# A change to a kernel

A Trainium2 kernel in Tile. Each change is traced through the code before it is run; then its result is given, and at the end why.

## The inputs

From the reference program:

~~~python
D_MODEL = 2048
BATCH = 1
SEQ = 256
DEPTH = 2
MOBA_WIDTH = D_MODEL // 2
MOBA_HEAD_DIM = 64
MOBA_HEADS = MOBA_WIDTH // MOBA_HEAD_DIM
MOBA_BLOCK = 256
MOBA_TOPK = 3
MOBA_Q_CHUNK = 16
ROPE_THETA = 500000.0
ROPE_DIM = MOBA_HEAD_DIM // 4
GMLP_WIDTH = D_MODEL - MOBA_WIDTH
GMLP_CHUNK = 128
GMLP_GROUP_DIM = 128
GMLP_GROUPS = GMLP_WIDTH // GMLP_GROUP_DIM
GMLP_LN_EPS = 1e-5
EVEN_IN_WIDTH = 3 * MOBA_WIDTH + 2 * GMLP_WIDTH
RWKV_HEAD_DIM = 64
RWKV_HEADS = D_MODEL // RWKV_HEAD_DIM
DECAY_LORA = 96
AAA_LORA = 96
MV_LORA = 64
GATE_LORA = 256
RWKV_GN_EPS = 64e-5
D_FF = ((8 * D_MODEL // 3 + 255) // 256) * 256
CONV_WIDTH = 3
NORM_EPS = 1e-6
N_EVEN = (DEPTH + 1) // 2
N_ODD = DEPTH // 2
N_VRES = max(N_ODD - 1, 0)
kernel_name = 'hybrid_moba_gmlp_rwkv7_convffn'
_first_inputs = setup_inputs
_narrow_inputs = setup_inputs
~~~

The reference program's inputs, by name, type and shape:

~~~text
x: float32 [1, 256, 2048]
mix_norm_g: float32 [2, 2048]
ffn_norm_g: float32 [2, 2048]
final_norm_g: float32 [2048]
even_w_in: float32 [1, 2048, 5120]
even_w_out: float32 [1, 2048, 2048]
sgu_ln_g: float32 [1, 1024]
sgu_ln_b: float32 [1, 1024]
sgu_w: float32 [1, 8, 128, 128]
sgu_b: float32 [1, 8, 128]
rwkv_mu: float32 [1, 6, 2048]
rwkv_w_rkv: float32 [1, 3, 2048, 2048]
rwkv_w_o: float32 [1, 2048, 2048]
rwkv_w0: float32 [1, 2048]
rwkv_w1: float32 [1, 2048, 96]
rwkv_w2: float32 [1, 96, 2048]
rwkv_a0: float32 [1, 2048]
rwkv_a1: float32 [1, 2048, 96]
rwkv_a2: float32 [1, 96, 2048]
rwkv_g1: float32 [1, 2048, 256]
rwkv_g2: float32 [1, 256, 2048]
rwkv_k_k: float32 [1, 2048]
rwkv_k_a: float32 [1, 2048]
rwkv_r_k: float32 [1, 2048]
rwkv_gn_g: float32 [1, 2048]
rwkv_gn_b: float32 [1, 2048]
rwkv_v0: float32 [0, 2048]
rwkv_v1: float32 [0, 2048, 64]
rwkv_v2: float32 [0, 64, 2048]
ffn_w_up: float32 [2, 2048, 11264]
ffn_conv_w: float32 [2, 3, 5632]
ffn_conv_b: float32 [2, 5632]
ffn_w_down: float32 [2, 5632, 2048]
~~~

## The kernel

This version passes the check below. Parts that the changes do not touch are left out, as marked.

~~~python
import math
from contextlib import ExitStack
import numpy as np
import concourse.bass as bass
import concourse.tile as tile
from concourse import bass_utils, bacc, mybir
from concourse._compat import with_exitstack
F32 = mybir.dt.float32
F32R = mybir.dt.float32r
AF = mybir.ActivationFunctionType
ALU = mybir.AluOpType
AX = mybir.AxisListType
PSUM = bass.MemoryType.PSUM
P = 128
D = 2048
S = 256
KT = D // P
# ... lines 18 to 21 left out
def _vec_layout():
    off = 0
    for name, n in (("mix0", 16), ("ffn0", 16), ("mix1", 16), ("ffn1", 16), ("fin", 16),
                    ("mu", 96), ("w0", 16), ("a0", 16), ("kk", 16), ("ka", 16), ("rk", 16),
                    ("gnb", 16), ("cw0", 132), ("cb0", 44), ("cw1", 132), ("cb1", 44)):
        VEC[name] = off
# ... lines 28 to 38 stand in the diff
    def __init__(self, ctx, tc, a):
        self.ctx, self.tc, self.nc, self.a = ctx, tc, tc.nc, a
        nc = self.nc
        self.const = ctx.enter_context(tc.tile_pool(name="const", bufs=1))
        self.xpool = ctx.enter_context(tc.tile_pool(name="xpool", bufs=1))
        self.wpool = ctx.enter_context(tc.tile_pool(name="wpool", bufs=1))
        self.spool = ctx.enter_context(tc.tile_pool(name="spool", bufs=1))
        self.open_psum()
        self.x2 = [self.xpool.tile([P, 2, S], F32, name=f"x{k}") for k in range(KT // 2)]
        self.x = [self.x2[k // 2][:, k % 2] for k in range(KT)]
        self.vec = self.const.tile([P, NVEC], F32, name="vec")
        nc.sync.dma_start(self.vec[:, 0:16], a["vec"][:, 0:16])
# ... lines 51 to 56 stand in the diff
        self.psum = self.ctx.enter_context(ExitStack())
        self.pd = self.psum.enter_context(self.tc.tile_pool(name="pd", bufs=3, space=PSUM))
        self.pa = self.psum.enter_context(self.tc.tile_pool(name="pa", bufs=2, space=PSUM))
    def v(self, name, i=0, n=1):
        o = VEC[name] + i
        return self.vec[:, o:o + n]
    def load_w(self, src, n, np_=P):
        nc = self.nc
        raw = self.wpool.tile([P, 1024], F32, name="w_raw", bufs=4)
        nc.sync.dma_start(raw[:np_, :n], src)
        hi = self.wpool.tile([P, 1024], F32R, name="w_hi", bufs=3)
        lo = self.wpool.tile([P, 1024], F32R, name="w_lo", bufs=3)
# ... lines 69 to 113 stand in the diff
        self.nacc = None
        self.nxc = []
        self.npool, self.ntag = pool, tag
    def norm_square(self, k):
        nc = self.nc
        sq = self.spool.tile([P, S], F32, name="sq", bufs=2)
        nc.scalar.activation(sq, self.x[k], AF.Square)
        if k == KT - 1:
# ... lines 122 to 128 stand in the diff
        nc = self.nc
        x, g = self.x[k], self.v(self.ng, k)
# ... lines 131 to 141 left out
        self.norm_square(k)
        self.norm_gain(k)
# ... lines 144 to 150 stand in the diff
        ps = self.pa.tile([P, 512], F32, name="pa")
        for t in range(2):
            ts_ = slice(t * P, (t + 1) * P)
# ... lines 154 to 166 stand in the diff
        hi, lo = t[:, 0:S], t[:, S:2 * S]
        if len(src.shape) == 3:
            hi, lo = (z.rearrange("p (c t) -> p c t", c=2) for z in (hi, lo))
        nc.scalar.copy(hi, src)
# ... lines 171 to 178 stand in the diff
        for i in (k, k + 1):
            self.norm_gain(i)
    def even(self, xcp, ypool, ytag):
        nc, a = self.nc, self.a
        yc = [ypool.tile([P, 2 * S], F32R, name=ytag) for _ in range(KT)]
# ... lines 184 to 207 stand in the diff
                                         scale=self.rcol[:, t:t + 1])
                    st = ev.tile([P, 4, 6], F32, name="st", bufs=2)
                    mv = ev.tile([P, 4, 2], F32, name="mv", bufs=2)
                    rs = ev.tile([P, 4], F32, name="rs", bufs=2)
# ... lines 212 to 215 left out
                    for g in range(4):
                        nc.vector.tensor_scalar(gv[:, g], gv[:, g], mv[:, g, 0:1], rs[:, g:g + 1],
                                                op0=ALU.subtract, op1=ALU.mult)
                    gf = gv.rearrange("p a b -> p (a b)")
# ... lines 220 to 229 stand in the diff
                    nc.tensor.matmul(pm[:, c * P:(c + 1) * P], vn[:, c, g * P:(g + 1) * P], wm[:, g],
                                     start=True, stop=True)
                mx = ev.tile([P, 2, P], F32, name="mx", bufs=2)
# ... lines 233 to 236 left out
            vt = ev.tile([P, 2, 1024], F32, name="vt")
            for b in range(2):
                ps = self.dense_b(a["w_evb"][2 + b], xc)
                for t in range(2):
# ... lines 241 to 269 stand in the diff
        for h in range(2):
            sc = self.pa.tile([P, 512], F32, name="sc", bufs=2)
            nc.tensor.matmul(sc[:, 0:128], q[hs[h], 0:128], k[hs[h], 0:128], start=True, stop=True)
            nc.tensor.matmul(sc[:, 128:384], q[hs[h], 128:256], k[hs[h], :], start=True, stop=True)
            e = ev.tile([P, 384], F32, name="e", bufs=2)
            nc.vector.scalar_tensor_tensor(e, sc[:, 0:384], 0.125, cc("amask", 384),
                                           op0=ALU.mult, op1=ALU.add)
            mx = ev.tile([P, 4], F32, name="smx", bufs=2)
            for t, r in cols:
                nc.vector.tensor_reduce(mx[:, t:t + 1], e[:, r], axis=AX.X, op=ALU.max)
            nc.vector.tensor_scalar_mul(mx[:, 0:2], mx[:, 0:2], -1.0)
            for t, r in cols:
                nc.scalar.activation(e[:, r], e[:, r], AF.Exp, bias=mx[:, t:t + 1],
                                     accum_out=mx[:, 2 + t:3 + t])
            es.append(e)
            mxs.append(mx)
            yield
        for e, mx in zip(es, mxs):
            rc = ev.tile([P, 2], F32, name="src", bufs=2)
            nc.vector.reciprocal(rc, mx[:, 2:4])
            for t, r in cols:
                nc.vector.tensor_scalar_mul(e[:, r], e[:, r], rc[:, t:t + 1])
            pt = self.pa.tile([P, 512], F32, name="sc", bufs=2)
            for i in range(3):
                nc.tensor.transpose(pt[:, i * P:(i + 1) * P], e[:, i * P:(i + 1) * P], self.ident)
            pT = ev.tile([P, 384], F32, name="pT", bufs=2)
            nc.scalar.copy(pT, pt[:, 0:384])
            pTs.append(pT)
            yield
        po = self.pa.tile([P, 512], F32, name="pa")
        for h in range(2):
            vs = slice(p * P + 64 * h, p * P + 64 * h + 64)
            nc.tensor.matmul(po[hs[h], 0:256], vt[:, 0, vs], pTs[h][:, 0:256], start=True, stop=False)
            nc.tensor.matmul(po[hs[h], 128:256], vt[:, 1, vs], pTs[h][:, 256:384], start=False, stop=True)
        yield
        self.split(yc[p], po[:, 0:S])
    def ffn(self, l, xc):
        nc, a = self.nc, self.a
        hc = []
        with self.tc.tile_pool(name=f"ffn{l}", bufs=1) as fp:
            for j in range(FT):
# ... lines 311 to 317 stand in the diff
                for i in (1, 2):
                    nc.vector.scalar_tensor_tensor(cv, gt[:, i:i + S], self.v(f"cw{l}", i * FT + j), cv,
                                                   op0=ALU.mult, op1=ALU.add)
                ou, = self.dense_a(a[f"w_up{l}"][2 * j + 1], xc)
# ... lines 322 to 328 stand in the diff
                hc.append(t)
            self.norm_begin("fin" if l else "mix1", self.xcp if l else None, "xc")
            self.residual(a[f"w_dn{l}"], hc)
            self.norm_end()
# ... lines 333 to 341 stand in the diff
            rp = es.enter_context(tc.tile_pool(name="rw", bufs=1))
            mp = es.enter_context(tc.tile_pool(name="rwm", bufs=16))
# ... lines 344 to 346 left out
            hv = rp.tile([P, 4, 16], F32, name="hv")
            nc.vector.tensor_scalar_mul(hv[:, 0], self.v("w0", 0, 16), 0.5)
# ... lines 349 to 358 stand in the diff
            with tc.tile_pool(name="rwh", bufs=1) as hp:
# ... lines 360 to 419 stand in the diff
                yc = []
                def part(p0, p1):
                    for p in range(p0, p1):
                        t = mp.tile([P, 2 * S], F32R, name="mx")
                        self.split(t, vt[:, :, p * P:(p + 1) * P])
# ... lines 425 to 433 stand in the diff
                    inp = self.pair_in(i, sp, w) if i < 16 else iter(())
                    if i == 16:
                        part(0, KO)
# ... lines 437 to 444 stand in the diff
            self.residual(a["w_o1b"], yc[KO:], 2)
            return self.norm_end()
    def bank(self, tag, bufs):
        return self.pq.tile([P, 512], F32, name=tag, bufs=bufs)
    def mm3(self, o, wh, wl, t, start, stop):
        xh, xl = t[:, 0:S], t[:, S:2 * S]
# ... lines 451 to 454 left out
    def pair_in(self, p, sp, w):
        nc, a, cc, hv = self.nc, self.a, self.cc, self.hv
        mm, tt, act = nc.tensor.matmul, nc.vector.tensor_tensor, nc.scalar.activation
        c4 = lambda t: t.rearrange("p (c t) -> p c t", c=4)
        wh, wl = self.load_w(a["w_l2"][p, :, 0:2 * P], 2 * P)
        pz = self.bank("pf", 2)
# ... lines 461 to 467 stand in the diff
        th = sp.tile([P, 4, 65], F32, name="th")
        nc.gpsimd.memset(th[:, :, 0:1], 0.0)
        act(th[:, :, 1:65], c4(pz[:, 0:S]), AF.Tanh, scale=0.5, bias=hv[:, 0, p:p + 1])
        ta = sp.tile([P, S], F32, name="ta", bufs=2)
        act(ta, pz[:, S:2 * S], AF.Tanh, scale=0.5, bias=hv[:, 1, p:p + 1])
        nc.vector.tensor_scalar_add(th[:, :, 1:65], th[:, :, 1:65], 1.0)
        cs = sp.tile([P, 4, 65], F32, name="cs")
        flat = lambda t: t.rearrange("p c t -> p (c t)")
        nc.vector.tensor_tensor_scan(flat(cs), cc("rst", 260), flat(th), 0.0, op0=ALU.mult, op1=ALU.add)
        tt(th, cs, cs[:, :, 32:33].to_broadcast([P, 4, 65]), op=ALU.subtract)
        yield
        E = sp.tile([P, 4, 65], F32, name="E", bufs=2)
        Ei = sp.tile([P, 4, 65], F32, name="Ei", bufs=2)
        act(flat(E), flat(th), AF.Exp, scale=-DEC)
        act(flat(Ei), flat(th), AF.Exp, scale=DEC)
        fs = sp.tile([P, 3], F32, name="fs", bufs=3)
        tt(fs, E[:, 0:3, 64], Ei[:, 1:4, 0], op=ALU.mult)
        kp = sp.tile([P, S], F32, name="kp", bufs=2)
        nc.vector.tensor_scalar(kp, ta, hv[:, 2, p:p + 1], hv[:, 3, p:p + 1], op0=ALU.mult, op1=ALU.add)
        nc.vector.tensor_scalar(ta, ta, 0.5, 0.5, op0=ALU.mult, op1=ALU.add)
        yield
# ... lines 489 to 518 stand in the diff
        mm, tt = nc.tensor.matmul, nc.vector.tensor_tensor
        hs = [slice(0, 64), slice(64, 128)]
        c2 = lambda t: t.rearrange("p (c t) -> p c t", c=2)
        c4 = lambda t: t.rearrange("p (c t) -> p c t", c=4)
        d = w[p]
        Ei, E, kk, ar = d["Ei"], d["E"], d["kk"], d["ar"]
# ... lines 525 to 557 stand in the diff
        tm = sp.tile([P, 3, P], F32, name="tm", bufs=2)
        nc.scalar.copy(tm.rearrange("p a t -> p (a t)"), pt[:, 0:384])
        yield
        X = sp.tile([P, 4, 32], F32, name="X")
# ... lines 562 to 568 stand in the diff
        tt(Z, Z, cc("eye", 32).unsqueeze(1).to_broadcast([P, 4, 32]), op=ALU.add)
        nc.vector.transpose(flat(X), flat(Z))
# ... lines 571 to 591 left out
            nc.gpsimd.tensor_mul(Z6[:, :, j], Z, cc("par", 1, j).unsqueeze(2).to_broadcast([P, 4, 32]))
        py = self.bank("pi", 1)
# ... lines 594 to 607 left out
        d.update(AQ=AQ, tm=tm, Z=Z6.rearrange("p i two n -> p i (two n)"))
    def pair_out(self, p, sp, w):
        nc, a, cc = self.nc, self.a, self.cc
        mm, tt = nc.tensor.matmul, nc.vector.tensor_tensor
        hs = [slice(0, 64), slice(64, 128)]
        c2 = lambda t: t.rearrange("p (c t) -> p c t", c=2)
        d, vt = w[p], w["vt"]
        ar, AQ, tm, Z, fs, bo = (d[n] for n in ("ar", "AQ", "tm", "Z", "fs", "bo"))
        gng = sp.tile([P, P], F32, name="gng", bufs=2)
        nc.sync.dma_start(gng, a["gn_g"][:, p * P:(p + 1) * P].to_broadcast([P, P]))
        pc = slice(p * P, (p + 1) * P)
# ... lines 619 to 645 stand in the diff
                sn = sp.tile([P, 64], F32, name="sr", bufs=2)
# ... lines 647 to 652 left out
                st3 = sp.tile([P, 2, 64], F32, name="st", bufs=2)
                nc.vector.scalar_tensor_tensor(st3, sr.unsqueeze(1).to_broadcast([P, 2, 64]), fs[:, c:c + 1],
# ... lines 655 to 683 stand in the diff
        pg = self.bank("pc", 2)
        for i in range(2):
            self.mm3(pg[:, 0:S], wh[:, i * P:(i + 1) * P], wl[:, i * P:(i + 1) * P], w["sg"][i], i == 0, i == 1)
        g = sp.tile([P, S], F32, name="g")
        nc.scalar.copy(g, pg[:, 0:S])
        for c in range(2):
            nc.tensor.transpose(pg[:, S + c * P:S + (c + 1) * P], on2[:, c], self.ident)
        nc.vector.scalar_tensor_tensor(vt[:, :, pc], c2(pg[:, S:2 * S]), self.v("gnb", p), c2(g),
# ... lines 692 to 703 stand in the diff
        e = min(live, key=lambda t: (t[2] + 0.5) / t[1])
        e[2] += 1
        if next(e[0], live) is live:
            live.remove(e)
@with_exitstack
def tile_trunk(ctx: ExitStack, tc: tile.TileContext, a: dict, out):
    t = Trunk(ctx, tc, a)
    nc = t.nc
    with tc.tile_pool(name="xc", bufs=16) as xcp:
        t.xcp = xcp
        with tc.tile_pool(name="ye", bufs=16) as yp:
# ... lines 715 to 719 left out
        xc = t.rwkv(xcp)
        t.ffn(1, xc)
        t.final(out)
def _pack_a(w):
    k, m = w.shape
    return np.ascontiguousarray(
        w.reshape(k // P, P, m // P, P).transpose(2, 1, 0, 3).reshape(m // P, P, k))
# ... lines 727 to 730 left out
def _col(v):
    return np.asarray(v).reshape(-1, P).T
def _consts():
# ... lines 734 to 764 stand in the diff
    o = CSR["eye"]
# ... lines 766 to 775 left out
def layout(x, mix_norm_g, ffn_norm_g, final_norm_g, even_w_in, even_w_out, sgu_ln_g, sgu_ln_b, sgu_w,
# ... lines 777 to 782 left out
    mg, fg, mu = n(mix_norm_g), n(ffn_norm_g), n(rwkv_mu)[0]
# ... lines 784 to 789 left out
    a["vec"] = np.ascontiguousarray(np.concatenate(cols, axis=1))
# ... lines 791 to 797 stand in the diff
    a["w_out0"] = _pack_a(np.concatenate([wo[1024:], wo[:1024]]))
    a["sgu_wT"] = np.ascontiguousarray(n(sgu_w)[0].transpose(2, 0, 1))
# ... lines 800 to 836 left out
~~~

## The check

Each version is built for the chip and then run in the instruction-level simulator with its race detector on. The run must end, and the outputs must be finite and agree with the reference within bounds. A version can fail by a data race, a semaphore race, a deadlock, NaN or inf, wrong values, a read of memory that it has not written, or a refusal by the build. The simulator fills memory that was never written with NaN and refuses most reads of bytes that still belong to an earlier tile. Tile gives a tile its slot at its first write; tiles of one tag take their slots in the order in which the code first writes them, while other ready work may be reordered; a deadlock over slots is found when the kernel is built. The race detector takes semaphore waits and drains, with what follows from them, as order. Queue order serves between TensorE's matmuls and transposes, except in the row-tile case below; on another engine it does not order a compute instruction's write after an earlier compute instruction's read, whatever the distance. It also counts as data races, when nothing orders them, two engines on one PSUM bank and 32-partition quadrant, reads included; two matmuls from different row tiles of one tiling mode into one bank and quadrant; and two Pool instructions in which different Q7 cores both read or both write the same 16 partitions, the cores being counted from each operand's start partition. A wait on an engine's compute instruction covers its earlier compute instructions. Most reads of SBUF or PSUM bytes last written under another tensor's name are refused, padding included.

## Change 1, to the kernel above

~~~diff
--- before.py
+++ after.py
@@ -28,11 +28,11 @@
         off += n
     return off
 NVEC = _vec_layout()
-CST = {"ident": 0, "rot": 128, "cos": 256, "sin": 512, "amask": 768, "tril": 1152}
-NCST = 1152 + 128
+CST = {"ident": 0, "cos": 128, "sin": 384, "amask": 640, "tril": 1024}
+NCST = 1024 + 128
 LEVELS = (2, 4, 8, 16)
-CSR = {"aq": 0, "m1": 128, "eye": 160, "lev": 192, "par": 256, "sel": 258, "rst": 260}
-NCSR = 260 + 4 * 65
+CSR = {"aq": 0, "m1": 256, "eye": 288, "lev": 320, "par": 384, "sel": 386, "rst": 388}
+NCSR = 388 + 4 * 65
 DEC = math.exp(-0.5) / 2
 KO = 12
 class Trunk:
@@ -51,6 +51,8 @@
         self.ident = self.const.tile([P, 128], F32, name="ident")
         self.mean_col = self.const.tile([P, 1], F32, name="mean_col")
         nc.gpsimd.memset(self.mean_col, 1.0 / D)
+        warm = self.spool.tile([P, 1], F32, name="warm")
+        nc.scalar.activation(warm, self.mean_col, AF.Gelu)
         self.mhalf = self.const.tile([P, 16], F32, name="mhalf")
         nc.gpsimd.memset(self.mhalf, -0.5)
     def open_psum(self):
@@ -69,45 +71,64 @@
         nc.scalar.copy(hi[:np_, :n], raw[:np_, :n])
         nc.vector.tensor_sub(lo[:np_, :n], raw[:np_, :n], hi[:np_, :n])
         return hi, lo
-    def dense_ag(self, src, xc, ps, mw=P, sub=None):
+    def dense_ag(self, src, xc, ps, mw=P, sub=None, n=None):
         nc = self.nc
-        n = len(xc)
+        n = n or len(xc)
         w = mw * len(ps)
         step = 1024 // w
         for k0 in range(0, n, step):
             kn = min(step, n - k0)
             hi, lo = self.load_w(src[:, k0 * w:(k0 + kn) * w], kn * w)
             for k in range(k0, k0 + kn):
-                xh, xl = xc[k][:, 0:S], xc[k][:, S:2 * S]
                 for i, o in enumerate(ps):
                     j = (k - k0) * w + i * mw
                     h, l = hi[:, j:j + mw], lo[:, j:j + mw]
-                    nc.tensor.matmul(o, h, xh, start=k == 0, stop=False)
-                    nc.tensor.matmul(o, h, xl, start=False, stop=False)
-                    nc.tensor.matmul(o, l, xh, start=False, stop=k == n - 1)
+                    xh, xl = xc[k][:, 0:S], xc[k][:, S:2 * S]
+                    if o.shape[-1] == S:
+                        nc.tensor.matmul(o, h, xh, start=k == 0, stop=False)
+                        nc.tensor.matmul(o, h, xl, start=False, stop=False)
+                        nc.tensor.matmul(o, l, xh, start=False, stop=k == n - 1)
+                        continue
+                    if k < n - 1:
+                        nc.tensor.matmul(o, h, xc[k], start=k == 0, stop=False)
+                    nc.tensor.matmul(o[:, 0:S], l, xh, start=False, stop=False)
+                    if k == n - 1:
+                        nc.tensor.matmul(o, h, xc[k], start=False, stop=True)
                 if sub and (k + 1) % sub == 0:
                     yield
-    def dense_a(self, src, xc, mw=P, ms=1):
-        ps = [self.pd.tile([P, 512], F32, name="ps")[:mw, 0:S] for _ in range(ms)]
+    def dense_a(self, src, xc, mw=P, ms=1, two=True):
+        ps = [self.pd.tile([P, 512], F32, name="ps")[:mw, 0:S * (1 + two)] for _ in range(ms)]
         for _ in self.dense_ag(src, xc, ps, mw):
             pass
         return ps
-    def dense_b(self, src, xc, pre=lambda k: None):
+    def fold(self, out, o):
+        t = self.spool.tile([P, S], F32, name="half", bufs=2)[:o.shape[0]]
+        self.nc.scalar.copy(t, o[:, S:2 * S])
+        self.nc.vector.tensor_add(out, o[:, 0:S], t)
+    def accumulate(self, m, o):
+        for h in range(0, o.shape[-1], S):
+            self.nc.vector.tensor_add(self.x[m], o[:, h:h + S], self.x[m])
+    def dense_bg(self, src, xc, ps, pre=lambda k: None, one=0):
         nc = self.nc
         n = KT
-        ps = [self.pd.tile([P, 512], F32, name="ps") for _ in range(2)]
         for k0 in range(0, n, 2):
             pre(k0)
-            hi, lo = self.load_w(src[:, k0 * 512:(k0 + 2) * 512], 1024)
+            cut = 1 if k0 < one else 2
+            ws = [self.load_w(src[:, k * 512:(k + cut) * 512], 512 * cut) for k in range(k0, k0 + 2, cut)]
             for k in (k0, k0 + 1):
-                j = (k - k0) * 512
-                h, l = hi[:, j:j + 512], lo[:, j:j + 512]
+                j = (k - k0) % cut * 512
+                h, l = (z[:, j:j + 512] for z in ws[(k - k0) // cut])
                 for t in range(2):
                     xh = xc[k][:, t * P:(t + 1) * P]
                     xl = xc[k][:, S + t * P:S + (t + 1) * P]
                     nc.tensor.matmul(ps[t], xh, h, start=k == 0, stop=False)
                     nc.tensor.matmul(ps[t], xh, l, start=False, stop=False)
                     nc.tensor.matmul(ps[t], xl, h, start=False, stop=k == n - 1)
+            yield
+    def dense_b(self, src, xc, pre=lambda k: None, one=0):
+        ps = [self.pd.tile([P, 512], F32, name="ps") for _ in range(2)]
+        for _ in self.dense_bg(src, xc, ps, pre, one):
+            pass
         return ps
     def norm_begin(self, g, pool, tag):
         self.ng = g
@@ -122,7 +143,7 @@
             self.nlast = sq
         elif k == 0:
             self.nacc = self.spool.tile([P, S], F32, name="sqacc")
-            nc.gpsimd.tensor_copy(self.nacc, sq)
+            nc.gpsimd.tensor_scalar_add(self.nacc, sq, KT * 1e-6)
         else:
             nc.gpsimd.tensor_add(self.nacc, self.nacc, sq)
     def norm_gain(self, k):
@@ -144,7 +165,7 @@
     def rsqrt_cols(self, out, src, eps):
         t = self.spool.tile([P, 16], F32, name="rs_tmp", bufs=2)
         n = out.shape[-1]
-        self.nc.vector.tensor_scalar_add(t[:, :n], src, eps)
+        self.nc.gpsimd.tensor_scalar_add(t[:, :n], src, eps)
         self.nc.gpsimd.tensor_tensor(out, t[:, :n], self.mhalf[:, :n], op=ALU.pow)
     def norm_end(self):
         nc = self.nc
@@ -154,13 +175,14 @@
             nc.tensor.matmul(ps[:, t:t + 1], self.nacc[:, ts_], self.mean_col, start=True, stop=False)
             nc.tensor.matmul(ps[:, t:t + 1], self.nlast[:, ts_], self.mean_col, start=False, stop=True)
         self.rcol = self.spool.tile([P, 2], F32, name="rcol", bufs=2)
-        self.rsqrt_cols(self.rcol, ps[:, 0:2], 1e-6)
+        nc.gpsimd.tensor_tensor(self.rcol, ps[:, 0:2], self.mhalf[:, 0:2], op=ALU.pow)
         self.rb = self.spool.tile([P, S], F32, name="rb", bufs=1)
         pb = self.pa.tile([P, 512], F32, name="pa")
         for t in range(2):
             nc.tensor.matmul(pb[:, t * P:(t + 1) * P], self.rcol[:, t:t + 1].to_broadcast([P, P]),
                              self.ident, start=True, stop=True)
         nc.scalar.copy(self.rb, pb[:, 0:S])
+        self.pb = pb[:, 0:S]
         return self.nxc
     def split(self, t, src):
         nc = self.nc
@@ -171,8 +193,8 @@
         nc.vector.tensor_sub(lo, src, hi)
     def residual(self, w, xc, ms=1):
         for m in range(0, KT, ms):
-            for i, o in enumerate(self.dense_a(w[m // ms], xc, ms=ms)):
-                self.nc.vector.tensor_add(self.x[m + i], o, self.x[m + i])
+            for i, o in enumerate(self.dense_a(w[m // ms], xc, ms=ms, two=len(xc) >= KT and m < KT - 1)):
+                self.accumulate(m + i, o)
                 self.norm_feed(m + i)
     def first(self, k):
         self.nc.sync.dma_start(self.x2[k // 2], self.a["xT"][k // 2])
@@ -184,24 +206,33 @@
         with self.tc.tile_pool(name="even", bufs=1) as ev:
             self.norm_begin("mix0", xcp, "xc")
             xc = self.nxc
-            ps0 = self.dense_b(a["w_evb"][0], xc, self.first)
+            ps0 = self.dense_b(a["w_evb"][0], xc, self.first, 2)
             for k in range(KT):
                 self.norm_square(k)
             nc.sync.dma_start(self.ident, a["cst"][:, 0:128])
+            lnb = ev.tile([P, 3, 1024], F32, name="lnb")
             c2 = ev.tile([P, NCST - 128], F32, name="cst2")
-            nc.sync.dma_start(c2, a["cst"][:, 128:NCST])
             wsT = ev.tile([P, 8, P], F32, name="wsT")
-            nc.sync.dma_start(wsT, a["sgu_wT"])
-            lnb = ev.tile([P, 3, 1024], F32, name="lnb")
-            nc.sync.dma_start(lnb, a["sgu_vec"].to_broadcast([P, 3, 1024]))
-            nc.sync.dma_start(self.vec[:, 16:NVEC], a["vec"][:, 16:NVEC])
             cc = lambda n, w: c2[:, CST[n] - 128:CST[n] - 128 + w]
+            def gains(b):
+                cs = slice(512 * b, 512 * b + 512)
+                nc.sync.dma_start(lnb[:, 0:2, cs], a["sgu_vec"][:, 0:2, cs].to_broadcast([P, 2, 512]))
+            gains(0)
+            def consts(k):
+                if k == 6:
+                    gains(1)
+                elif k == 8:
+                    nc.sync.dma_start(lnb[:, 2], a["sgu_vec"][:, 2].to_broadcast([P, 1024]))
+                elif k == 10:
+                    nc.sync.dma_start(wsT, a["sgu_wT"])
+                elif k == 12:
+                    nc.sync.dma_start(c2, a["cst"][:, 128:NCST])
+                elif k == 14:
+                    nc.sync.dma_start(self.vec[:, 16:NVEC], a["vec"][:, 16:NVEC])
             self.norm_end()
-            wm = ev.tile([P, 8, P], F32, name="wm")
-            nc.vector.tensor_mul(wm, wsT, cc("tril", P).unsqueeze(1).to_broadcast([P, 8, P]))
             vn = ev.tile([P, 2, 1024], F32, name="vn")
             for b in range(2):
-                ps = ps0 if b == 0 else self.dense_b(a["w_evb"][b], xc)
+                ps = ps0 if b == 0 else self.dense_b(a["w_evb"][b], xc, consts)
                 for t in range(2):
                     gv = ev.tile([P, 4, P], F32, name="gv", bufs=2)
                     nc.scalar.activation(gv.rearrange("p a b -> p (a b)"), ps[t], AF.Gelu,
@@ -220,10 +251,13 @@
                     o = vn[:, t, b * 512:(b + 1) * 512]
                     nc.vector.tensor_mul(gf, gf, lnb[:, 0, b * 512:(b + 1) * 512])
                     nc.vector.tensor_add(o, gf, lnb[:, 1, b * 512:(b + 1) * 512])
+            wm = ev.tile([P, 8, P], F32, name="wm")
+            nc.vector.tensor_mul(wm, wsT, cc("tril", P).unsqueeze(1).to_broadcast([P, 8, P]))
             for g in range(8):
                 o, = self.dense_a(a["w_eva"][g], xc)
                 u = ev.tile([P, S], F32, name="u", bufs=2)
-                nc.vector.tensor_mul(u, o, self.rb)
+                self.fold(u, o)
+                nc.gpsimd.tensor_mul(u, u, self.rb)
                 nc.scalar.activation(u, u, AF.Gelu)
                 pm = self.pa.tile([P, 512], F32, name="pa")
                 for c in range(2):
@@ -241,29 +275,34 @@
                     nc.scalar.activation(vt[:, t, b * 512:(b + 1) * 512], ps[t], AF.Copy,
                                          scale=self.rcol[:, t:t + 1])
             w = dict(vt=vt, xc=xc, cc=cc)
+            for n in ("cos", "sin"):
+                w[n] = ev.tile([P, S], F32, name=n)
+                nc.gpsimd.tensor_mul(w[n], cc(n, S), self.rb)
             for p in range(9):
-                weave((self.heads_out(p - 1, ev, w, yc), 7) if p else (iter(()), 1),
-                      (self.heads_in(p, ev, w), 18) if p < 8 else (iter(()), 1))
+                heads = self.heads_in(p, ev, w) if p < 8 else iter(())
+                lead(heads, RL)
+                weave((self.heads_out(p - 1, ev, w, yc), 7) if p else (iter(()), 1), (heads, 18 - RL))
         return yc[8:] + yc[:8]
     def heads_in(self, p, ev, w):
         nc, cc = self.nc, w["cc"]
+        q = ev.tile([P, 2, S], F32, name="qk", bufs=2)
         for i in range(2):
-            o = self.pd.tile([P, 512], F32, name="ps")[:, 0:S]
+            o = self.pd.tile([P, 512], F32, name="ps")
             yield from self.dense_ag(self.a["w_eva"][8 + 2 * p + i], w["xc"], [o], sub=2)
             raw = ev.tile([P, S], F32, name="qraw", bufs=2)
-            nc.vector.tensor_mul(raw, o, self.rb)
-            pr = self.pa.tile([P, 512], F32, name="pr", bufs=1)
-            nc.tensor.matmul(pr[:, 0:S], cc("rot", P), raw, start=True, stop=True)
-            q = ev.tile([P, S], F32, name="qk", bufs=4)
-            nc.gpsimd.tensor_mul(q, raw, cc("cos", S))
+            self.fold(raw, o)
+            nc.gpsimd.tensor_mul(q[:, i], raw, w["cos"])
             s2 = ev.tile([P, S], F32, name="qs", bufs=2)
-            nc.vector.tensor_mul(s2, pr[:, 0:S], cc("sin", S))
-            nc.vector.tensor_add(q, q, s2)
-            w[p, i] = q
+            for j in range(4):
+                src, dst = (slice(32 * b, 32 * b + 32) for b in (j ^ 1, j))
+                (nc.gpsimd if j < RG[i] else nc.vector).tensor_mul(s2[dst], raw[src], w["sin"][src])
+            nc.vector.tensor_add(q[:, i], q[:, i], s2)
             yield
+        w[p] = q
     def heads_out(self, p, ev, w, yc):
         nc, cc, vt = self.nc, w["cc"], w["vt"]
-        q, k = w.pop((p, 0)), w.pop((p, 1))
+        qk = w.pop(p)
+        q, k = qk[:, 0], qk[:, 1]
         hs = [slice(0, 64), slice(64, 128)]
         cols = ((0, slice(0, 128)), (1, slice(128, 384)))
         es, mxs, pTs = [], [], []
@@ -311,7 +350,8 @@
                 og, = self.dense_a(a[f"w_up{l}"][2 * j], xc)
                 gt = fp.tile([P, 2 + S], F32, name="gt", bufs=2)
                 nc.gpsimd.memset(gt[:, 0:2], 0.0)
-                nc.vector.tensor_mul(gt[:, 2:2 + S], og, self.rb)
+                self.fold(gt[:, 2:2 + S], og)
+                nc.gpsimd.tensor_mul(gt[:, 2:2 + S], gt[:, 2:2 + S], self.rb)
                 cv = fp.tile([P, S], F32, name="cv", bufs=2)
                 nc.vector.tensor_scalar(cv, gt[:, 0:S], self.v(f"cw{l}", j), self.v(f"cb{l}", j),
                                         op0=ALU.mult, op1=ALU.add)
@@ -322,7 +362,8 @@
                 sg = fp.tile([P, S], F32, name="sg", bufs=2)
                 nc.scalar.activation(sg, cv, AF.Silu)
                 up = fp.tile([P, S], F32, name="up", bufs=2)
-                nc.vector.tensor_mul(up, ou, self.rb)
+                self.fold(up, ou)
+                nc.gpsimd.tensor_mul(up, up, self.rb)
                 nc.gpsimd.tensor_mul(up, up, sg)
                 t = fp.tile([P, 2 * S], F32R, name="hc", bufs=FT)
                 self.split(t, up)
@@ -333,9 +374,11 @@
     def final(self, out):
         nc = self.nc
         for k, t in enumerate(self.nxc):
-            e = nc.gpsimd if k % 3 == 2 else nc.vector
-            e.tensor_mul(t, t, self.rb.unsqueeze(1).to_broadcast([P, 2, S]))
-            nc.sync.dma_start(out[k], t)
+            for h in ((0, 1), (1, 2)) if k == 0 else ((0, 2),):
+                e, rb = (nc.gpsimd, self.rb) if k % 3 == 2 else (nc.vector, self.pb)
+                v = t[:, h[0]:h[1]]
+                e.tensor_mul(v, v, rb.unsqueeze(1).to_broadcast([P, h[1] - h[0], S]))
+                nc.sync.dma_start(out[k, :, h[0]:h[1]], v)
     def rwkv(self, xcp):
         nc, a, tc = self.nc, self.a, self.tc
         with ExitStack() as es:
@@ -349,10 +392,7 @@
             nc.vector.tensor_scalar_mul(hv[:, 1], self.v("a0", 0, 16), 0.5)
             nc.vector.tensor_scalar_mul(hv[:, 2], self.v("ka", 0, 16), 0.5)
             nc.vector.tensor_scalar(hv[:, 3], hv[:, 2], -1.0, 1.0, op0=ALU.mult, op1=ALU.add)
-            rk2 = rp.tile([P, 16, 2], F32, name="rk2")
-            for h in range(2):
-                nc.vector.tensor_scalar_mul(rk2[:, :, h], self.v("rk", 0, 16), self.cc("sel", 1, h))
-            self.hv, self.rk2 = hv, rk2
+            self.hv = hv
             vt = rp.tile([P, 2, D], F32, name="vt")
             tl = [rp.tile([P, 2 * S], F32R, name=f"tl{i}") for i in range(2)]
             sg = [rp.tile([P, 2 * S], F32R, name=f"sg{i}") for i in range(2)]
@@ -360,60 +400,92 @@
                 hd, xv = [], []
                 om = hp.tile([P, 16], F32, name="om")
                 nc.vector.tensor_scalar(om, self.v("mu", 48, 16), -1.0, 1.0, op0=ALU.mult, op1=ALU.add)
-                def spread(t, m):
+                def spread(t, m, k):
                     nc.scalar.copy(t[:, 0:S], m)
-                    nc.gpsimd.tensor_sub(t[:, S:2 * S], m, t[:, 0:S])
+                    e = nc.vector if k % LD == LD - 1 else nc.gpsimd
+                    e.tensor_sub(t[:, S:2 * S], m, t[:, 0:S])
                 for k in range(KT):
                     t = hp.tile([P, 2 * S + 1], F32, name=f"hd{k}")
                     nc.gpsimd.memset(t[:, 0:1], 0.0)
                     hd.append(t)
-                for k in range(KT):
-                    h, prev = hd[k][:, 1:S + 1], hd[k][:, 0:S]
-                    nc.vector.scalar_tensor_tensor(h, self.x[k], self.v("mix1", k), self.rb,
-                                                   op0=ALU.mult, op1=ALU.mult)
-                    m = hp.tile([P, S], F32, name="mix", bufs=3)
-                    nc.scalar.activation(m, h, AF.Identity, scale=om[:, k:k + 1])
-                    nc.vector.scalar_tensor_tensor(m, prev, self.v("mu", 48 + k), m,
-                                                   op0=ALU.mult, op1=ALU.add)
-                    t = xcp.tile([P, 2 * S], F32R, name="xc")
-                    spread(t, m)
-                    xv.append(t)
-                for t in hd:
-                    nc.gpsimd.tensor_sub(t[:, S + 1:2 * S + 1], t[:, 0:S], t[:, 1:S + 1])
-                def mix(i, pool, tag, bufs=None):
-                    out = []
+                def first():
                     for k in range(KT):
+                        h, prev = hd[k][:, 1:S + 1], hd[k][:, 0:S]
+                        nc.vector.scalar_tensor_tensor(h, self.x[k], self.v("mix1", k), self.pb,
+                                                       op0=ALU.mult, op1=ALU.mult)
+                        m = hp.tile([P, S], F32, name="mix", bufs=3)
+                        nc.scalar.activation(m, h, AF.Identity, scale=om[:, k:k + 1])
+                        nc.vector.scalar_tensor_tensor(m, prev, self.v("mu", 48 + k), m,
+                                                       op0=ALU.mult, op1=ALU.add)
+                        t = xcp.tile([P, 2 * S], F32R, name="xc")
+                        spread(t, m, k)
+                        xv.append(t)
+                        yield
+                def mixes(i, out, pool, tag, bufs=None):
+                    for k in range(KT):
+                        if i == 1:
+                            d = hd[k]
+                            (nc.vector if k % 2 else nc.gpsimd).tensor_sub(
+                                d[:, S + 1:2 * S + 1], d[:, 0:S], d[:, 1:S + 1])
                         m = hp.tile([P, S], F32, name="mix", bufs=3)
                         t = pool.tile([P, 2 * S], F32R, name=tag, bufs=bufs)
                         nc.vector.scalar_tensor_tensor(m, hd[k][:, S + 1:2 * S + 1], self.v("mu", 16 * i + k),
                                                        hd[k][:, 1:S + 1], op0=ALU.mult, op1=ALU.add)
-                        spread(t, m)
+                        spread(t, m, k)
                         out.append(t)
-                    return out
+                        yield
                 def value(b):
-                    ps = self.dense_b(a["w_v1"][b], xv)
+                    ps = [self.pd.tile([P, 512], F32, name="ps") for _ in range(2)]
+                    yield from self.dense_bg(a["w_v1"][b], xv, ps)
                     for t in range(2):
                         nc.scalar.copy(vt[:, t, b * 512:(b + 1) * 512], ps[t])
-                value(0)
-                xw = mix(1, hp, "mv", 8)
-                o, = self.dense_a(a["w_l1w"], xw, 96)
-                m = hp.tile([P, S], F32, name="mix", bufs=3)
-                nc.scalar.activation(m[:96], o, AF.Tanh)
-                self.split(tl[0][:96], m[:96])
-                value(1)
-                xa = mix(4, hp, "mv", 8)
-                o, = self.dense_a(a["w_l1a"], xa, 96)
-                self.split(tl[1][:96], o)
-                value(2)
-                xg = mix(5, hp, "mv", 8)
-                for i, o in enumerate(self.dense_a(a["w_l1g"], xg, P, 2)):
+                    yield
+                def lora(i, src, mw, ms, xc, post):
+                    g = mixes(i, xc, hp, "mv", 8)
+                    yield from take(g, LA)
+                    ps = [self.pa.tile([P, 512], F32, name="sc", bufs=2)[:mw] for _ in range(ms)]
+                    dg = self.dense_ag(src, xc, ps, mw, sub=1, n=KT)
+                    for k in range(KT):
+                        next(dg)
+                        next(g, None)
+                        yield
+                    next(dg, None)
+                    post(ps)
+                    yield
+                def post_w(ps):
                     m = hp.tile([P, S], F32, name="mix", bufs=3)
-                    nc.scalar.activation(m, o, AF.Tanh, scale=0.5)
-                    nc.vector.tensor_scalar(m, m, 0.5, 0.5, op0=ALU.mult, op1=ALU.add)
-                    self.split(sg[i], m)
-                xk = mix(2, mp, "mx")
-                value(3)
-                xr = mix(0, xcp, "xc")
+                    self.fold(m[:96], ps[0])
+                    nc.scalar.activation(m[:96], m[:96], AF.Tanh)
+                    self.split(tl[0][:96], m[:96])
+                def post_a(ps):
+                    m = hp.tile([P, S], F32, name="mix", bufs=3)
+                    self.fold(m[:96], ps[0])
+                    self.split(tl[1][:96], m[:96])
+                def post_g(ps):
+                    for i, o in enumerate(ps):
+                        m = hp.tile([P, S], F32, name="mix", bufs=3)
+                        self.fold(m, o)
+                        nc.scalar.activation(m, m, AF.Tanh, scale=0.5)
+                        nc.vector.tensor_scalar(m, m, 0.5, 0.5, op0=ALU.mult, op1=ALU.add)
+                        self.split(sg[i], m)
+                xk, xr = [], []
+                mk, mr = mixes(2, xk, mp, "mx"), mixes(0, xr, xcp, "xc")
+                lw = lora(1, a["w_l1w"], 96, 1, [], post_w)
+                la = lora(4, a["w_l1a"], 96, 1, [], post_a)
+                lg = lora(5, a["w_l1g"], P, 2, [], post_g)
+                f = first()
+                lead(f, 4)
+                v0 = value(0)
+                for k in range(8):
+                    lead(f, 2)
+                    lead(v0, 1)
+                    if k >= 4:
+                        lead(lw, 1)
+                weave((v0, 1), (value(1), 9), (lw, 16 + LA - 4), (take(mk, 8), 8))
+                weave((value(2), 9), (la, 17 + LA), (mk, 8))
+                v3 = value(3)
+                lead(v3, 1)
+                weave((v3, 8), (lg, 17 + LA), (mr, MR))
             w = dict(xk=xk, xr=xr, vt=vt, tl=tl, sg=sg)
             self.psum.close()
             with tc.tile_pool(name="rws", bufs=1) as sp, tc.tile_pool(name="pq", bufs=1, space=PSUM) as self.pq:
@@ -425,9 +497,9 @@
                         yc.append(t)
                 def early(m0, m1):
                     for m in range(m0, m1):
-                        o = self.bank("pd", 2)[:, 0:S]
+                        o = self.bank("pd", 2)
                         yield from self.dense_ag(a["w_o1"][m], yc, [o], sub=2)
-                        nc.vector.tensor_add(self.x[m], o, self.x[m])
+                        self.accumulate(m, o)
                 for i in range(18):
                     out = self.pair_out(i - 2, sp, w) if i >= 2 else iter(())
                     solve = self.pair_solve(i - 1, sp, w) if 0 <= i - 1 < 16 else iter(())
@@ -437,8 +509,7 @@
                         inp = early(0, 8)
                     if i == 17:
                         inp = early(8, KT)
-                    weave((out, 16), (take(solve, NA), NA), (take(inp, NB), NB))
-                    weave((solve, 12), (inp, 20 - NB))
+                    weave((out, 17), (solve, NA), (inp, NB))
             self.open_psum()
             part(KO, KT)
             self.norm_begin("ffn1", xcp, "xc")
@@ -461,7 +532,7 @@
         for i in range(2):
             self.mm3(pz[:, i * S:(i + 1) * S], wh[:96, i * P:(i + 1) * P], wl[:96, i * P:(i + 1) * P],
                      w["tl"][i], True, True)
-        pk = self.bank("pd", 2)[:, 0:S]
+        pk = self.bank("pd", 2)
         dk = self.dense_ag(a["w_kr"][2 * p], w["xk"], [pk], sub=2)
         next(dk)
         yield
@@ -489,30 +560,36 @@
         yield from dk
         kk = sp.tile([P, S], F32, name="kkt", bufs=2)
         sq = sp.tile([P, S], F32, name="ksq")
-        act(kk, pk, AF.Copy, scale=self.v("kk", p))
-        act(sq, pk, AF.Square, scale=self.v("kk", p))
-        tt(kp, pk, kp, op=ALU.mult)
-        pr = self.bank("pd", 2)[:, 0:S]
+        kr = sp.tile([P, S], F32, name="kr", bufs=2)
+        self.fold(kr, pk)
+        act(kk, kr, AF.Copy, scale=self.v("kk", p))
+        act(sq, kr, AF.Square, scale=self.v("kk", p))
+        nc.gpsimd.tensor_mul(kp, kr, kp)
+        pr = self.bank("pd", 2)
         dr = self.dense_ag(a["w_kr"][2 * p + 1], w["xr"], [pr], sub=2)
         next(dr)
         yield
         pn = self.bank("pf", 2)
         for c in range(2):
-            mm(pn[:, 2 * c:2 * c + 2], sq[:, c * P:(c + 1) * P], cc("sel", 2), start=True, stop=True)
+            nc.tensor.transpose(pn[:, c * P:(c + 1) * P], sq[:, c * P:(c + 1) * P], self.ident)
         n4 = sp.tile([P, 2, 4], F32, name="n4", bufs=2)
-        nc.vector.tensor_scalar_max(n4[:, 0], pn[:, 0:4], 1e-24)
+        nc.vector.tensor_reduce(n4[:, 0], c4(pn[:, 0:S]), axis=AX.X, op=ALU.add)
+        nc.gpsimd.tensor_scalar_max(n4[:, 0], n4[:, 0], 1e-24)
         nc.gpsimd.tensor_tensor(n4[:, 1], n4[:, 0], self.mhalf[:, 0:4], op=ALU.pow)
         yield from dr
-        ar = sp.tile([P, 4, 2, 64], F32, name="ar", bufs=3)
-        tt(ar[:, :, 1], c4(pr), E[:, :, 1:65], op=ALU.mult)
+        ar = sp.tile([P, 2, 4, 64], F32, name="ar", bufs=3)
+        ge = lambda t: t.rearrange("p (g e) t -> p g e t", e=2)
+        rr = sp.tile([P, S], F32, name="kr", bufs=2)
+        self.fold(rr, pr)
+        tt(ar[:, :, 0::3], ge(c4(rr)), ge(E)[:, :, :, 1:65], op=ALU.mult)
         rk = sp.tile([P, S], F32, name="rkt")
-        tt(rk, pr, kp, op=ALU.mult)
+        nc.vector.scalar_tensor_tensor(rk, rr, self.v("rk", p), kp, op0=ALU.mult, op1=ALU.mult)
         yield
         pb = self.bank("pf", 2)
         for c in range(2):
-            mm(pb[:, 2 * c:2 * c + 2], rk[:, c * P:(c + 1) * P], self.rk2[:, p], start=True, stop=True)
+            nc.tensor.transpose(pb[:, c * P:(c + 1) * P], rk[:, c * P:(c + 1) * P], self.ident)
         bo = sp.tile([P, 4], F32, name="bo", bufs=3)
-        nc.vector.tensor_copy(bo, pb[:, 0:4])
+        nc.vector.tensor_reduce(bo, c4(pb[:, 0:S]), axis=AX.X, op=ALU.add)
         w[p] = dict(E=E, Ei=Ei, fs=fs, kk=kk, kp=kp, ta=ta, n4=n4, ar=ar, bo=bo)
     def pair_solve(self, p, sp, w):
         nc, cc = self.nc, self.cc
@@ -525,33 +602,35 @@
         bk = sp.tile([P, 2, 256], F32, name="bk")
         kp = d["kp"].rearrange("p (c e t) -> p c e t", c=2, e=2)
         Ei2 = Ei.rearrange("p (c e) t -> p c e t", e=2)
+        be = sp.tile([P, S], F32, name="be")
+        nc.gpsimd.tensor_mul(c4(be), c4(d["ta"]), Ei[:, :, 1:65])
         for e in range(2):
             nc.gpsimd.tensor_mul(bk[:, :, 192 * e:192 * e + 64], kp[:, :, e], Ei2[:, :, e, 1:65])
         nx = sp.tile([P, 4, 64], F32, name="nx")
-        nc.vector.tensor_copy(nx, d["n4"][:, 1].unsqueeze(2).to_broadcast([P, 4, 64]))
+        nc.gpsimd.tensor_copy(nx, d["n4"][:, 1].unsqueeze(2).to_broadcast([P, 4, 64]))
         pn = self.bank("pf", 2)
         for c in range(2):
             nc.tensor.transpose(pn[:, c * P:(c + 1) * P],
                                 nx[:, 2 * c:2 * c + 2].rearrange("p h n -> p (h n)"), self.ident)
         tt(kk, kk, pn[:, 0:S], op=ALU.mult)
         yield
-        be = sp.tile([P, S], F32, name="be")
-        nc.gpsimd.tensor_mul(c4(be), c4(d["ta"]), Ei[:, :, 1:65])
-        tt(ar[:, :, 0], c4(kk), E[:, :, 0:64], op=ALU.mult)
+        ge = lambda t: t.rearrange("p (g e) t -> p g e t", e=2)
+        tt(ar[:, :, 1:3], ge(c4(kk)), ge(E)[:, :, :, 0:64], op=ALU.mult)
         tt(bk[:, :, 64:192], c2(be), c2(kk), op=ALU.mult)
         yield
         AQ = sp.tile([P, 4, 2, P], F32, name="AQ", bufs=2)
         bk4 = bk.rearrange("p c (e n) -> p (c e) n", e=2)
+        ar4 = ar.rearrange("p g (e a) t -> p (g e) (a t)", e=2)
         pqs = [self.bank("pf", 2) for _ in range(2)]
         for c in range(4):
             for h in range(2):
-                mm(pqs[h][:, c * P:(c + 1) * P], bk4[hs[h], c], ar[hs[h], c].rearrange("p a t -> p (a t)"),
+                mm(pqs[h][:, c * P:(c + 1) * P], bk4[hs[h], c], ar4[hs[h], c],
                    start=True, stop=True)
             if c == 1:
                 yield
         for h in range(2):
-            tt(AQ[:, 2 * h:2 * h + 2].rearrange("p i e t -> p (i e) t"), c4(pqs[h]),
-               cc("aq", P).unsqueeze(1).to_broadcast([P, 4, P]), op=ALU.mult)
+            tt(AQ[:, 2 * h:2 * h + 2].rearrange("p i e t -> p i (e t)"), c2(pqs[h]),
+               cc("aq", 2 * P).unsqueeze(1).to_broadcast([P, 2, 2 * P]), op=ALU.mult)
         pt = self.bank("pf", 2)
         for c in range(3):
             nc.tensor.transpose(pt[:, c * P:(c + 1) * P], bk4[:, c], self.ident)
@@ -562,7 +641,7 @@
         Z = sp.tile([P, 4, 32], F32, name="Z")
         qs = [slice(32 * q, 32 * q + 32) for q in range(4)]
         flat = lambda t: t.rearrange("p a t -> p (a t)")
-        AT = lambda q, t: AQ[qs[q], :, 1 - q // 2, 32 * t:32 * t + 32]
+        AT = lambda q, t: AQ[qs[q], :, 1 - q // 2, 32 * (t + q // 2 * 2):32 * (t + q // 2 * 2) + 32]
         for q in range(4):
             (nc.vector if q % 2 else nc.gpsimd).tensor_mul(
                 Z[qs[q]], AT(q, q % 2), cc("m1", 32)[qs[q]].unsqueeze(1).to_broadcast([32, 4, 32]))
@@ -619,27 +698,29 @@
         UV = sp.tile([P, 4, P], F32, name="UV")
         for e in range(2):
             nc.gpsimd.tensor_copy(UV[hs[e], e::2], vt[hs[e], :, pc])
+        on = sp.tile([P, 4, 64], F32, name="on")
+        on2 = on.rearrange("p (c h) n -> p c (h n)", c=2)
+        ar4 = ar.rearrange("p g (e a) t -> p (g e) (a t)", e=2)
         po = self.bank("po", 1)
         st = sr = None
         for c in range(4):
             g, e = c // 2, c % 2
             hv, hu = hs[e], hs[1 - e]
             uh = lambda h: UV[:, c, 64 * h:64 * h + 64]
-            pR = self.bank("pc", 2)
+            pc_ = po[:, c * P:(c + 1) * P]
             if c:
-                mm(pR[hu, 0:P], ar[:, c, 0], st, start=True, stop=False)
+                mm(pc_, ar4[:, c], st, start=True, stop=False)
             for h in range(2):
-                mm(pR[hu, h * 64:h * 64 + 64], AQ[hv, 2 * h + g, e, 0:64], uh(h)[hv],
+                mm(pc_[hu, h * 64:h * 64 + 64], AQ[hv, 2 * h + g, e, 64 * (1 - e):64 * (2 - e)], uh(h)[hv],
                    start=c == 0, stop=c == 0 or h == 1)
             R = sp.tile([P, P], F32, name="R")
-            nc.scalar.copy(R[hu], pR[hu, 0:P])
+            nc.scalar.copy(R[hu], pc_[hu])
             yield
             pU = self.bank("pc", 2)
             for h in range(2):
                 mm(pU[hu, h * 64:h * 64 + 64], Z[hu, 2 * h + g], R[hu, h * 64:h * 64 + 64], start=True, stop=True)
             nc.vector.tensor_scalar_mul(UV[hu, c], pU[hu, 0:P], -1.0)
             yield
-            oc = st
             if c < 3:
                 for h in range(2):
                     mm(pU[hs[h], P:P + 64], tm[:, c, hs[h]], uh(h), start=True, stop=True)
@@ -655,29 +736,27 @@
                                                cc("sel", 2).unsqueeze(2).to_broadcast([P, 2, 64]),
                                                op0=ALU.mult, op1=ALU.mult)
                 st = st3.rearrange("p h n -> p (h n)")
-            if c:
-                mm(po[hv, g * P:(g + 1) * P], ar[:, c, 1], oc, start=True, stop=False)
             for h in range(2):
-                mm(po[hv, g * P + h * 64:g * P + h * 64 + 64], AQ[:, 2 * h + g, e, 64:128], uh(h),
+                mm(pc_[hv, h * 64:h * 64 + 64], AQ[:, 2 * h + g, e, 64 * e:64 * e + 64], uh(h),
                    start=c == 0, stop=c == 0 or h == 1)
+            nc.scalar.copy(on2[hv, g], pc_[hv])
             yield
         s6 = sp.tile([P, 4, 6], F32, name="s6", bufs=2)
         mv = sp.tile([P, 4, 2], F32, name="mv4", bufs=2)
         rs = sp.tile([P, 4], F32, name="rs4", bufs=2)
-        on = sp.tile([P, 4, 64], F32, name="on")
-        o4 = po[:, 0:S].rearrange("p (i n) -> p i n", i=4)
         for i in range(4):
-            nc.vector.bn_stats(s6[:, i], o4[:, i])
+            nc.vector.bn_stats(s6[:, i], on[:, i])
             nc.vector.bn_aggr(mv[:, i], s6[:, i])
         self.rsqrt_cols(rs, mv[:, :, 1], 64e-5)
         yield
+        mb = sp.tile([P, 4], F32, name="mb", bufs=2)
+        nc.gpsimd.scalar_tensor_tensor(mb, mv[:, :, 0], -1.0, rs, op0=ALU.mult, op1=ALU.mult)
         for i in range(4):
-            nc.vector.tensor_scalar(on[:, i], o4[:, i], mv[:, i, 0:1], rs[:, i:i + 1],
-                                    op0=ALU.subtract, op1=ALU.mult)
-        on2 = on.rearrange("p (c h) n -> p c (h n)", c=2)
-        tt(on2, on2, gng.unsqueeze(1).to_broadcast([P, 2, P]), op=ALU.mult)
+            nc.scalar.activation(on[:, i], on[:, i], AF.Identity, scale=rs[:, i:i + 1], bias=mb[:, i:i + 1])
+        nc.gpsimd.tensor_mul(on2, on2, gng.unsqueeze(1).to_broadcast([P, 2, P]))
+        yield
         for i in range(4):
-            nc.vector.scalar_tensor_tensor(on[:, i], vt[:, i // 2, p * P + 64 * (i % 2):p * P + 64 * (i % 2) + 64],
+            nc.gpsimd.scalar_tensor_tensor(on[:, i], vt[:, i // 2, p * P + 64 * (i % 2):p * P + 64 * (i % 2) + 64],
                                            bo[:, i:i + 1], on[:, i], op0=ALU.mult, op1=ALU.add)
         yield
         wh, wl = self.load_w(a["w_l2"][p, :, 2 * P:4 * P], 2 * P)
@@ -692,12 +771,17 @@
                                        op0=ALU.add, op1=ALU.mult)
         del w[p]
         yield
-NA, NB = 6, 3
+NA, NB = 14, 20
+RG, RL = (1, 1), 3
+LA, LD, MR = 8, 6, 18
 def take(g, n):
     for _ in range(n):
         if next(g, g) is g:
             return
         yield
+def lead(g, n):
+    for _ in take(g, n):
+        pass
 def weave(*gens):
     live = [[g, n, 0] for g, n in gens]
     while live:
@@ -734,31 +818,29 @@
     c = np.zeros((P, NCST), np.float32)
     i = np.arange(P)
     c[:, 0:128] = np.eye(P, dtype=np.float32)
-    rot = np.zeros((P, P), np.float32)
     cos = np.ones((P, S), np.float32)
     sin = np.zeros((P, S), np.float32)
     inv = np.power(np.float32(500000.0), -np.arange(0, 16, 2, dtype=np.float32) / np.float32(16))
     ang = np.arange(S, dtype=np.float32)[None, :] * inv.astype(np.float32)[:, None]
-    for h in range(2):
-        b = 64 * h
-        for j in range(8):
-            rot[b + 8 + j, b + j] = -1.0
-            rot[b + j, b + 8 + j] = 1.0
-            cos[b + j] = cos[b + 8 + j] = np.cos(ang[j])
-            sin[b + j] = sin[b + 8 + j] = np.sin(ang[j])
-    c[:, 128:256] = rot
-    c[:, 256:512] = cos
-    c[:, 512:768] = sin
+    for b in (0, 64):
+        cos[b:b + 8] = cos[b + 32:b + 40] = np.cos(ang)
+        sin[b:b + 8] = np.sin(ang)
+        sin[b + 32:b + 40] = -np.sin(ang)
+    o = CST["cos"]
+    c[:, o:o + S] = cos
+    o = CST["sin"]
+    c[:, o:o + S] = sin
     diag = np.where(i[None, :] <= i[:, None], 0.0, NEG)
-    c[:, 768:896] = diag
-    c[:, 1024:1152] = diag
-    c[:, 1152:1280] = (i[:, None] <= i[None, :])
+    o = CST["amask"]
+    c[:, o:o + P] = diag
+    c[:, o + 2 * P:o + 3 * P] = diag
+    c[:, CST["tril"]:] = (i[:, None] <= i[None, :])
     return c
 def _consts_odd():
     c = np.zeros((P, NCSR), np.float32)
     s, t = np.arange(P)[:, None] % 64, np.arange(64)[None, :]
-    c[:, 0:64] = s < t
-    c[:, 64:128] = s <= t
+    for i in range(4):
+        c[:, 64 * i:64 * i + 64] = s < t if i in (1, 2) else s <= t
     r, j = np.arange(P)[:, None] % 32, np.arange(32)[None, :]
     o = CSR["m1"]
     c[:, o:o + 32] = np.where((r % 2 == 0) & (j == r + 1), -1.0, 0.0)
@@ -791,7 +873,9 @@
     a["cst"] = _consts()
     w = n(even_w_in)[0]
     q, k, v, u, vg = (w[:, i * 1024:(i + 1) * 1024] for i in range(5))
-    qp, kp = _pack_a(q), _pack_a(k)
+    d = np.r_[0:8, 16:40, 8:16, 40:64]
+    perm = (np.arange(16)[:, None] * 64 + d).reshape(-1)
+    qp, kp = _pack_a(q[:, perm]), _pack_a(k[:, perm])
     a["w_eva"] = np.concatenate([_pack_a(u), np.stack([qp, kp], 1).reshape(16, P, D)])
     a["w_evb"] = np.concatenate([_pack_b(vg), _pack_b(v)])
     wo = n(even_w_out)[0]
~~~

### Trace

1. Hunks in order.
 - CST/CSR: offsets move, "rot" goes, "aq" widens to 256 columns.
 - `__init__`: a warm-up Gelu on `mean_col`.
 - `dense_ag`, `dense_a`: 512-wide PSUM outputs. `fold`, `accumulate` and `dense_bg` are new.
 - `norm_square`: the epsilon enters `nacc`. `rsqrt_cols`: the add goes to Pool. `norm_end`: one Pool `pow` on `ps`; `self.pb` is kept.
 - `even`, `heads_in`: later constant DMAs, rotation by partition slices, the "pr" bank gone.
 - `ffn`, `final`: fold, and `pb` as a Vector operand.
 - `rwkv`: generators and weaving; lora banks under "sc".
 - `pair_in`, `pair_solve`, `pair_out`: a new `ar` layout, transposes plus reductions, `po` as four column blocks.
 - Host side: permuted q/k columns, new constants.

2. Layout offsets. "cos" 128..384, "sin" 384..640, "amask" 640..1024, "tril" 1024..1152 = NCST. "aq" 0..256, "m1" 288-32=256..288, "eye" 288..320, "lev" 320..384, "par" 384, "sel" 386, "rst" 388 plus 260. They are contiguous. `c2` holds columns from 128, and `cc` subtracts 128.

3. Does the wide accumulation in `dense_ag` give the same sum? With n=16, at k=0 `matmul(o, h, xc[0], start=True)` writes all 512 columns, h·xh in 0:256 and h·xl in 256:512; then `o[:, 0:S]` receives l·xh. At k=7 the same happens without start. At k=15 the l·xh product comes first and the full-width product closes with stop=True. `fold` adds the halves: one PSUM input `o[:, 0:S]` and one SBUF input `t` on Vector, and the copy of the other half goes through Scalar. 512 fp32 fill exactly one bank. `residual` passes `two=False` for short xc and for m=15; there the width is 256 and the old branch runs. `accumulate` loops over h=0,256 or only h=0. The sums agree.

4. PSUM count. Trunk pools: "ps" 3, "pa" 2, "sc" 2 = 7 banks. In the odd part: "pf" 2, "pd" 2, "pc" 2, "pi" 1, "po" 1 = 8. Both fit.

5. Epsilon. `tensor_scalar_add(self.nacc, sq, KT * 1e-6)` adds 1.6e-5 on each of 128 partitions; the product with `mean_col` = 1/2048 gives 128·1.6e-5/2048 = 1e-6. The value is right, and both operands are SBUF tiles from `spool`.

6. What does the next stage read? In `norm_end`, `ps = self.pa.tile([P, 512], F32, name="pa")`, and `self.pa` is opened with `space=PSUM`. The two matmuls write `ps[:, t:t + 1]`. The old line was `self.rsqrt_cols(self.rcol, ps[:, 0:2], 1e-6)`, whose first instruction was `nc.vector.tensor_scalar_add(t[:, :n], src, eps)`: Vector read PSUM into the SBUF tile `rs_tmp`, and Pool took its `pow` from there. The new line is `nc.gpsimd.tensor_tensor(self.rcol, ps[:, 0:2], self.mhalf[:, 0:2], op=ALU.pow)`. Its first input is PSUM and its engine is Pool, with no copy between. The engine is named explicitly, so no automatic choice can reroute it. The Trainium skill, on its PSUM page, states that GpSimd has no PSUM read port and that a Pool instruction with a PSUM operand fails the back end's verifier. This is an illegal operand, emitted unconditionally at the first `self.norm_end()` in `even`, and again at each later norm.

7. Are other Pool operands in PSUM? `rsqrt_cols` is now Pool throughout; the printed call passes `mv[:, :, 1]`, an SBUF tile. The even call lies in left-out lines; `mv` there is an `ev` tile as well, but which slice is passed is not shown. In `ffn`, `gt` and `up` are folded into SBUF first. In `final`, `k % 3 == 2` picks `self.rb`, the SBUF copy, for Pool, and `pb` only for Vector. In `pair_in`, `kr`, `kp` and `n4` are SBUF; `tensor_reduce` of `pn` is on Vector. In `pair_out`, `on`, `vt`, `bo` and `mb` are SBUF. Step 6 stands alone among printed lines.

8. Does the rotation still give RoPE? `d` puts dims 0:8 at 0..7 and 8:16 at 32..39. For j=0, dst 0:32, src 32:64: raw times `sin[32:40]` = -sin gives -x2·sin; for j=1, src 0:32 gives +x1·sin. Rows without rotation have sin 0. Both inputs of each multiply start in quadrant `src`, so the two-quadrant hang condition does not apply. q and k share the permutation, so their scores are unchanged.

9. The `ar` layout. Slots per g are r, k, k, r. `ar[:, :, 0::3]` is r and `ar[:, :, 1:3]` is k. `ar4[:, c]` gives (r,k) for e=0 and (k,r) for e=1. The mask is strict for blocks 1 and 2. For e=0, AQ's k part is at 64..128, which `64 * (1 - e)` selects; for e=1 it is at 0..64. The r part uses `64 * e`. In `AT`, q=0,1 take e=1 with offset 0, q=2,3 take e=0 with offset 64. Consistent.

10. The `po` bank. For c=0, two single products with start=True write disjoint columns, so clearing bits loses nothing. For c=1, `mm(pc_, ar4[:, 1], st, start=True)` writes 128 partitions of its block, then AQ products add into `hu` and later `hv`. The next start comes with c=2, after c=1's `hv` products in PE order, so no open sum loses its bits. `R` and `on2` are copied by Scalar from the quadrants written; Tile serializes engines on a bank.

11. Constants moved in `even`. `lnb` columns 0:512 are loaded by `gains(0)` before b=0 uses them; columns 512:1024 at k=6 of the b=1 stream; `wsT` at k=10 and `c2` at k=12, before `wm`, which now follows the loop. `ident` is loaded before `norm_end`. Each read has its writer earlier in the text.

12. Weighing. Values and bank order hold where traced. The Pool read of `ps[:, 0:2]` is certain on every schedule and is met while building, before any simulation could show a race or a wrong number. The forecast is that the build refuses the kernel at `norm_end`'s `pow`; what remains uncertain is only how strictly the builder checks Pool operands.

Verdict before the run: the build refuses it (chance of passing: 6 in 100).

### Result

The version was refused by the build.

~~~text
ValueError: I-382 (InstTensorTensor): ins[0], tensor 'pa_376', is in PSUM, which the Pool engine (nc.gpsimd) cannot read or write, and the compiler refuses it. Issue this instruction on nc.vector or nc.scalar, or give it a tensor in SBUF
  line 917, in kernel: tile_trunk(tc, aps, out)
  line 799, in tile_trunk: yc = t.even(xcp, yp, "ye")
  line 232, in even: self.norm_end()
  line 178, in norm_end: nc.gpsimd.tensor_tensor(self.rcol, ps[:, 0:2], self.mhalf[:, 0:2], op=ALU.pow)
~~~

## Trying a fix

Step 6 found this fault: `ins[0]`, tensor `pa_376`, is `ps[:, 0:2]` in `norm_end`, read by the Pool `pow` at line 178 of the message. A Vector copy into `self.rcol` supplies SBUF data and keeps the epsilon in `nacc`.

~~~diff
--- before.py
+++ after.py
@@ -176,5 +176,6 @@
             nc.tensor.matmul(ps[:, t:t + 1], self.nlast[:, ts_], self.mean_col, start=False, stop=True)
         self.rcol = self.spool.tile([P, 2], F32, name="rcol", bufs=2)
-        nc.gpsimd.tensor_tensor(self.rcol, ps[:, 0:2], self.mhalf[:, 0:2], op=ALU.pow)
+        nc.vector.tensor_copy(self.rcol, ps[:, 0:2])
+        nc.gpsimd.tensor_tensor(self.rcol, self.rcol, self.mhalf[:, 0:2], op=ALU.pow)
         self.rb = self.spool.tile([P, S], F32, name="rb", bufs=1)
         pb = self.pa.tile([P, 512], F32, name="pa")
~~~

Vector may read PSUM, and the `pow` then has only SBUF operands. It works in place on `rcol`, element for element, with Tile ordering copy, power and readers; no tile or bank is added. The build stopped early, so a later fault may have been hidden: the Pool `scalar_tensor_tensor` calls, or the Pool multiply in `heads_in` whose cores read `raw[32:64]` differently from the full-height multiply. These keep the forecast moderate. Chance of passing: 66 in 100.

The patched version was refused by the build.

~~~text
ValueError: I-12883: Engine Pool is invalid for TensorScalarPtr instruction. Must be DVE. A scalar_tensor_tensor runs only on the Vector engine (DVE), and the compiler refuses the program. Use nc.vector.scalar_tensor_tensor
  line 805, in tile_trunk: xc = t.rwkv(xcp)
  line 513, in rwkv: weave((out, 17), (solve, NA), (inp, NB))
  line 791, in weave: if next(e[0], live) is live:
  line 754, in pair_out: nc.gpsimd.scalar_tensor_tensor(mb, mv[:, :, 0], -1.0, rs, op0=ALU.mult, op1=ALU.mult)
~~~

### A second try, on top of the first

The first fault is gone: the build passes `even` and reaches `rwkv`, where a second fault that it hid now shows. At line 754 of the message, `pair_out` issues `nc.gpsimd.scalar_tensor_tensor` to form `mb`, minus the mean times `rs`. The message says instruction I-12883 must be on DVE, the Vector engine, whatever its operands. The change added this line. It also moved the multiply-add of `vt`, `bo` and `on` from `nc.vector` to `nc.gpsimd`, the same slip a few lines below, which the build would meet next. A repair that keeps `scalar_tensor_tensor` has to supply the Vector engine in both places. Splitting each into Pool multiply and add would also do. `mb`, the Scalar normalization and the Pool multiply by `gng` stay.

~~~diff
--- before.py
+++ after.py
@@ -752,5 +752,5 @@
         yield
         mb = sp.tile([P, 4], F32, name="mb", bufs=2)
-        nc.gpsimd.scalar_tensor_tensor(mb, mv[:, :, 0], -1.0, rs, op0=ALU.mult, op1=ALU.mult)
+        nc.vector.scalar_tensor_tensor(mb, mv[:, :, 0], -1.0, rs, op0=ALU.mult, op1=ALU.mult)
         for i in range(4):
             nc.scalar.activation(on[:, i], on[:, i], AF.Identity, scale=rs[:, i:i + 1], bias=mb[:, i:i + 1])
@@ -758,5 +758,5 @@
         yield
         for i in range(4):
-            nc.gpsimd.scalar_tensor_tensor(on[:, i], vt[:, i // 2, p * P + 64 * (i % 2):p * P + 64 * (i % 2) + 64],
+            nc.vector.scalar_tensor_tensor(on[:, i], vt[:, i // 2, p * P + 64 * (i % 2):p * P + 64 * (i % 2) + 64],
                                            bo[:, i:i + 1], on[:, i], op0=ALU.mult, op1=ALU.add)
         yield
~~~

No printed `scalar_tensor_tensor` remains on Pool. Both moved instructions have SBUF tensor operands starting at partition 0, and Tile orders them after `rs` from Pool and the `gng` multiply. Values and tile counts stay as they were. Slots and races were not yet checked over the whole kernel: the weaving in `rwkv` and the differing Pool cores on `raw[32:64]` in `heads_in` remain the main risks, so the forecast is only moderately favourable. Chance of passing: 72 in 100.

The patched version passed the check.

The run confirms both repairs together in simulation; the patched version was not run on a chip. The patch cures both faults. It gives up the move of the `vt`, `bo`, `on` multiply-add to Pool, and puts `mb` and one small copy on Vector. "Splitting each into Pool multiply and add would also do" is wrong for `mb`, which needs two multiplies and no add.

## Why change 1 failed

Two rules about the Pool engine decide the case, and the builder applies each. Pool cannot read or write PSUM; the first message says so, and so does the Trainium skill's PSUM page. Before the change the Vector add inside `rsqrt_cols` protected `norm_end`: it carried the values into the SBUF tile `rs_tmp`, on which Pool then worked.

The second rule concerns the instruction, not the memory: a `scalar_tensor_tensor` runs only on Vector. Before the change the multiply-add in `pair_out` stood on `nc.vector`, and `mb` did not exist.

On a chip. The build refuses this version, so no program exists and nothing reaches a chip.

The trace in hindsight. Step 6 decided the first refusal: it found the exact instruction, operand and call that the message names.

Step 10 miscounts: "For c=0, two single products". There are four, two into `hu` and two into `hv`, all with start=True and stop=True; each is complete on its own, so its conclusion holds.

Step 7 rested partly on a left-out call in `even`, and said so. Its list covered only the memory of Pool operands; no step asked whether Pool takes `nc.gpsimd.scalar_tensor_tensor` at all. The first try's run answered that for `mb`, which was refused with all its operands in SBUF. The patched version moves both uses in `pair_out` to Vector and passes.

The first result settles the doubt in step 12 about how strictly the builder checks Pool operands.

To carry over. When a change removes or moves to Pool the Vector or Scalar instruction that first read a matmul's result, or gives Pool any new operand, check in which memory each input and output of the Pool instruction lies; a PSUM tile there is refused. For each instruction moved to Pool or added there, check also that Pool takes that kind of instruction at all.
